# A change to a kernel

A Trainium2 kernel in Tile. Each change is traced through the code before it is run; then its result is given, and at the end why.

## The inputs

From the reference program:

~~~python
D_MODEL = 1024
BATCH = 1
SEQ = 1024
DEPTH = 1
SWA_Q_HEADS = 8
SWA_KV_HEADS = 2
SWA_GROUP = SWA_Q_HEADS // SWA_KV_HEADS
FOX_HEADS = 8
HEAD_DIM = D_MODEL // (SWA_Q_HEADS + FOX_HEADS)
D_SWA = SWA_Q_HEADS * HEAD_DIM
D_SWA_KV = SWA_KV_HEADS * HEAD_DIM
D_FOX = FOX_HEADS * HEAD_DIM
D_MIX = D_SWA + D_FOX
WINDOW = 128
BLOCK = 128
D_FF = 2816
MACARON = 0.5
ALPHA = (2.0 * DEPTH) ** 0.25
BETA = (8.0 * DEPTH) ** -0.25
LN_EPS = 1e-5
RMS_EPS = 1e-6
N_MODS = 9
IN_SPLITS = (D_SWA, D_SWA_KV, D_SWA_KV, D_FOX, D_FOX, D_FOX, FOX_HEADS)
D_IN = D_SWA + 2 * D_SWA_KV + 3 * D_FOX + FOX_HEADS
kernel_name = "hymba_swa_sink_fox_macaron_deepnorm_adaln"
_drawn_inputs = setup_inputs
def setup_inputs(seed: int = 0) -> dict:
    key = jax.random.key(seed)
    ks = jax.random.split(key, 32)
    f32 = jnp.float32
    L, D = DEPTH, D_MODEL
    nrm = lambda k, shape: jax.random.normal(k, shape, f32)
    x = nrm(ks[0], (BATCH, SEQ, D))
    c = nrm(ks[1], (BATCH, D))
    w_ada = nrm(ks[2], (L, D, N_MODS * D)) * (0.5 * D ** -0.5)
    b_ada = nrm(ks[3], (L, N_MODS * D)) * 0.01
    ffn1_w_gate = nrm(ks[4], (L, D, D_FF)) * D ** -0.5
    ffn1_w_up = nrm(ks[5], (L, D, D_FF)) * D ** -0.5
    ffn1_w_down = nrm(ks[6], (L, D_FF, D)) * (BETA * D_FF ** -0.5)
    w_q_a = nrm(ks[7], (L, D, D_SWA)) * D ** -0.5
    w_k_a = nrm(ks[8], (L, D, D_SWA_KV)) * D ** -0.5
    w_v_a = nrm(ks[9], (L, D, D_SWA_KV)) * (BETA * D ** -0.5)
    w_q_b = nrm(ks[10], (L, D, D_FOX)) * D ** -0.5
    w_k_b = nrm(ks[11], (L, D, D_FOX)) * D ** -0.5
    w_v_b = nrm(ks[12], (L, D, D_FOX)) * (BETA * D ** -0.5)
    w_f = nrm(ks[13], (L, D, FOX_HEADS)) * D ** -0.5
    w_in = jnp.concatenate([w_q_a, w_k_a, w_v_a, w_q_b, w_k_b, w_v_b, w_f], axis=-1)
    b_forget = 2.0 + 0.5 * nrm(ks[14], (L, FOX_HEADS))
    swa_sinks = 0.5 * nrm(ks[15], (L, SWA_Q_HEADS))
    grp_gain = 1.0 + 0.02 * nrm(ks[16], (L, D_MIX))
    w_out = nrm(ks[17], (L, D_MIX, D)) * (BETA * D_MIX ** -0.5)
    ffn2_w_gate = nrm(ks[18], (L, D, D_FF)) * D ** -0.5
    ffn2_w_up = nrm(ks[19], (L, D, D_FF)) * D ** -0.5
    ffn2_w_down = nrm(ks[20], (L, D_FF, D)) * (BETA * D_FF ** -0.5)
    ln1_g = 1.0 + 0.02 * nrm(ks[21], (L, D))
    ln1_b = 0.02 * nrm(ks[22], (L, D))
    ln2_g = 1.0 + 0.02 * nrm(ks[23], (L, D))
    ln2_b = 0.02 * nrm(ks[24], (L, D))
    ln3_g = 1.0 + 0.02 * nrm(ks[25], (L, D))
    ln3_b = 0.02 * nrm(ks[26], (L, D))
    return {"x": x, "c": c, "w_ada": w_ada, "b_ada": b_ada,
            "ffn1_w_gate": ffn1_w_gate, "ffn1_w_up": ffn1_w_up, "ffn1_w_down": ffn1_w_down,
            "w_in": w_in, "b_forget": b_forget, "swa_sinks": swa_sinks,
            "grp_gain": grp_gain, "w_out": w_out,
            "ffn2_w_gate": ffn2_w_gate, "ffn2_w_up": ffn2_w_up, "ffn2_w_down": ffn2_w_down,
            "ln1_g": ln1_g, "ln1_b": ln1_b, "ln2_g": ln2_g, "ln2_b": ln2_b,
            "ln3_g": ln3_g, "ln3_b": ln3_b}
def setup_inputs(seed=0):
    import zlib
    import numpy as np
    out = dict(_drawn_inputs(seed))
    spreads = {}
    factors = {'b_ada': 4.163,
     'swa_sinks': 6.107,
     'grp_gain': 16.62,
     'ln2_g': 2.862,
     'ln2_b': 2.816,
     'ln3_g': 7.774,
     'ln3_b': 7.832}
    for name, (base, spread) in spreads.items():
        noise = np.random.default_rng([zlib.crc32(name.encode()), seed]).standard_normal(out[name].shape)
        drawn = base * np.exp(spread * noise) if base else spread * noise
        out[name] = __import__('jax').numpy.asarray(drawn.astype(out[name].dtype))
    for name, factor in factors.items():
        out[name] = (out[name] * factor).astype(out[name].dtype)
    return out
~~~

## The kernel

This version passes the check below. Parts that the changes do not touch are left out, as marked.

~~~python
import math
import concourse.bass as bass
import concourse.tile as tile
from concourse import mybir
from concourse._compat import with_exitstack
F32 = mybir.dt.float32
F32R = mybir.dt.float32r
AF = mybir.ActivationFunctionType
ALU = mybir.AluOpType
PSUM = bass.MemoryType.PSUM
DRAM = bass.MemoryType.DRAM
P = 128
D = 1024
S = 1024
HT = 512
KD = D // P
NT = S // P
DFF = 2816
NF = DFF // P
NG = NF // 2
HD = 64
NH = 8
ALPHA = 2.0 ** 0.25
LN_EPS = 1e-5
RMS_EPS = 1e-6
BIG = 1e30
QS = 1.0 / math.sqrt(HD)
NV1 = 5 * HD
NV2 = 5 * HD + NH
TAIL = 2
LOOK = 1
SECOND = 3
EARLY = 3
RATIO = 1.25
RATIO2 = 0.3
KEEP = 8
RING = dict(h=(14, 8192), z=(4, 4096), q=(4, 4096), w=(6, 4096), u=(6, 2048), t=(7, 2048), b=(2, 4096))
BANK = dict(mm=3, o=1, y=2, tp=2)
@with_exitstack
def layer_kernel(ctx, tc, xT, x, c, adaT, adab, wg1, wu1, wd1, wqk, wv1, wv2, bf, sinks,
                 gain, wout, wg2, wu2, wd2, lnrow, lncol, consts, albias, out):
    nc = tc.nc
    V, A, G, T, DMA = nc.vector, nc.scalar, nc.gpsimd, nc.tensor, nc.sync
    sb = ctx.enter_context(tc.tile_pool(name="sb", bufs=1))
    ps = ctx.enter_context(tc.tile_pool(name="ps", bufs=1, space=PSUM))
    dr = ctx.enter_context(tc.tile_pool(name="dr", bufs=1, space=DRAM))
    uid = [0]
    def mk(pool, shape, dt, tag, bufs):
        uid[0] += 1
        return pool.tile(shape, dt, tag=tag, name=f"{tag}_{uid[0]}", bufs=bufs)
    def st(tag, shape, dt=F32):
        assert 4 * math.prod(shape[1:]) <= RING[tag][1], (tag, shape)
        return mk(sb, shape, dt, tag, RING[tag][0])
    def const(shape, name, dt=F32):
        return sb.tile(shape, dt, tag=name, name=name, bufs=1)
    def small(shape, tag, bufs=2):
        return mk(sb, shape, F32, "s_" + tag, bufs)
    def psum(tag):
        return mk(ps, [P, HT], F32, tag, BANK[tag])
    def dram(shape, name, dt=F32):
        return dr.tile(shape, dt, tag=name, name=name, bufs=1)
# ... lines 62 to 73 left out
    def mod(m):
        return modc[:, m * KD:(m + 1) * KD]
    def mod_b(m):
        return bcol[:, m * KD:(m + 1) * KD]
    def split(hi, lo, src):
        A.copy(hi, src)
        V.tensor_tensor(lo, src, hi.bitcast(F32), ALU.subtract)
    def mm3(o, lh, ll, rh, rl, start, stop):
        T.matmul(o, lh, rh, start=start, stop=False)
        T.matmul(o, lh, rl, start=False, stop=False)
        T.matmul(o, ll, rh, start=False, stop=stop)
    def halves(t):
        return [t[:, :HT], t[:, HT:]]
    def htiles():
        return [st("h", [P, 4, HT], F32R) for _ in range(2)]
    silu = st("b", [P, D])
    def ada_mul(w, j):
        m = j // KD
        s = 0.125 if m in (2, 8) else 0.5
        V.tensor_tensor_reduce(w, w, silu, scale=s, scalar=bcol[:, j:j + 1], op0=ALU.mult,
                               op1=ALU.add, accum_out=modc[:, j:j + 1])
    def ada_block(m, d):
        j = m * KD + d
        w = st("q", [P, D])
        DMA.dma_start(w, adaT[j * P:(j + 1) * P, :])
        ada_mul(w, j)
    gate_row = dram([3, KD, P], "gate_row")
    def gate_store(i, m):
        pt = psum("tp")
        T.transpose(pt[:KD, :P], mod(m), ident)
        r = small([32, P], "row", 1)[:KD]
        A.copy(r, pt[:KD, :P])
        DMA.dma_start(gate_row[i], r)
    def gate_load(i):
        g = st("b", [P, D])
        DMA.dma_start(g, gate_row[i].rearrange("a b -> (a b)").partition_broadcast(P))
        return g
    def rows2(i, scale=None, ring="h"):
        rr = [st("b", [P, D]) for _ in range(2)] if ring == "b" else [st("h", [P, 2, D])]
        rr = rr if ring == "b" else [rr[0][:, q] for q in range(2)]
        for q in range(2):
            DMA.dma_start(rr[q], lnrow[i + q].partition_broadcast(P))
            if scale is not None:
                A.mul(rr[q], rr[q], scale)
        return rr
    def ln_stats(src):
        s6 = small([P, 2, 6], "bn", 4)
        V.bn_stats(s6[:, 0], src[:, :HT])
        V.bn_stats(s6[:, 1], src[:, HT:])
        mv = small([P, 2], "mv", 4)
        V.bn_aggr(mv, s6)
        ve = small([P, 1], "ve", 4)
        V.tensor_scalar(ve, mv[:, 1:2], LN_EPS, None, op0=ALU.add)
        rs = small([P, 1], "rs", 4)
        G.tensor_tensor(rs, ve, nhalf[:, :1], ALU.pow)
        return mv, rs
    def ln_norm(src):
        mv, rs = ln_stats(src)
        V.tensor_scalar(src, src, mv[:, 0:1], rs, op0=ALU.subtract, op1=ALU.mult)
    def fold_mod(i, msh, msc, name):
        scc = const([P, KD], name + "_sc")
        shc = const([P, KD], name + "_sh")
        V.tensor_tensor(scc, lnc[:, 2 * i], mod(msc), ALU.mult)
        V.tensor_tensor(shc, lnc[:, 2 * i + 1], mod(msc), ALU.mult)
        V.tensor_tensor(shc, shc, mod(msh), ALU.add)
        return scc, shc
    def ht_chunk(zn, m, d, dst):
        pt = psum("tp")
        for k in range(4):
            T.transpose(pt[:, k * P:(k + 1) * P], zn[k][:, d * P:(d + 1) * P], ident)
        A.activation(dst, pt, AF.Identity, bias=m[1][:, d:d + 1], scale=m[0][:, d:d + 1])
    ANAMES = ("A11", "S1", "A12", "A22", "S2", "S3", "S4")
    aT = [dram([7, NG, P, HT], f"aT{i}") for i in range(2)]
    def a_store(ai, g, a):
        def store(n, src, eng=G):
            i = ANAMES.index(n)
            eng.dma_start(aT[ai][i:i + 2, g].rearrange("q p c -> p q c"), src.rearrange("p (q c) -> p q c", q=2))
# ... lines 151 to 178 left out
    def t_split(n, ops, d):
        if n not in ops:
            ops[n] = htiles()
        split(ops[n][0][:, d], ops[n][1][:, d], ops["s" + n, d])
    ORDER = (1, 6, 2, 5, 7, 3, 4)
    ORDER0 = (6, 5, 3, 7, 4)
    def w_ops(w, c, order=ORDER):
# ... lines 186 to 192 left out
        def put(name, src):
            o = st("w", [P, 2, 4 * P], F32R)
            split(o[:, 0], o[:, 1], src)
            res[name] = o
        src = {1: r[0, 0], 2: r[0, 1], 3: r[0, 1], 4: r.get((1, 1)), 7: r.get((1, 0))}
# ... lines 198 to 209 left out
    BOP = {1: "B11", 2: "B21", 3: "B22", 4: "T4", 5: "T1", 6: "T2", 7: "T3"}
    BANKS = "y mm y o mm y mm".split()
    def product(i, wo, ops, bank):
        p = psum(bank)
        w, (bh, bl) = wo[i], ops[BOP[i]]
        for d in range(4):
            ds = slice(d * P, (d + 1) * P)
            mm3(p, w[:, 0, ds], w[:, 1, ds], bh[:, d], bl[:, d], d == 0, d == 3)
        return p
    beside = []
    class Seven:
        def __init__(self, ops, use):
            self.ops, self.use, self.n, self.wo = ops, use, 0, {}
# ... lines 223 to 255 left out
    def gu_pair(ops):
        a = []
        def use_gate(j, hf, t):
            if not a:
                a.extend(st("z", [P, S]) for _ in range(2))
            s = halves(a[j])[hf]
            A.activation(s, t, AF.Tanh, scale=0.5)
            V.scalar_tensor_tensor(s, s, 1.0, t, op0=ALU.add, op1=ALU.mult)
        def use_up(j, hf, t):
            s = halves(a[j])[hf]
            V.tensor_tensor(s, s, t, ALU.mult)
        return a, Seven(ops, use_gate), Seven(ops, use_up)
    def gate_up(wg, wu, ops, ai, g0, wo, a=None, begun=()):
        ahead = list(begun)
        def order_of(s):
            return ORDER0 if s.n else ORDER
        def go(s):
            if s.n:
                s.use(0, 0, s.c11)
            s.run(order_of(s))
# ... lines 276 to 286 left out
    DOWN = (("A11", "B11"), ("A12", "B21"), ("S4", "B22"), ("S2", "T2"), ("S1", "T1"), ("S3", "T3"), ("A22", "T4"))
    PBANKS = ("tp tp y y", "mm mm mm o", "y y mm mm")
    def down(ai, wd, gate, alpha, load, steps_a, tail=TAIL):
# ... lines 290 to 323 left out
        def operands(an, bn, g, ring):
            if ring == "h":
                t = st("h", [P, 2, 2, HT], F32R)
                a, w = t[:, 0], t[:, 1]
            else:
                a, w = (st(q, [P, 2, HT], F32R) for q in (ring[0], ring[-1]))
            r = st("u", [P, HT])
            DMA.dma_start(r, aT[ai][ANAMES.index(an), g])
            split(a[:, 0], a[:, 1], r)
            split(w[:, 0], w[:, 1], weight(bn, g))
            return a, w
        def stash():
            return st("h", [P, 4, HT])
        def add_to(xt, k, n, s, eng=G):
            y = xt[k][:, cols[n]]
            eng.tensor_tensor(s, s, gate[:, cols[n]], ALU.mult)
            V.scalar_tensor_tensor(y, y, alpha, s, op0=ALU.mult, op1=ALU.add)
        def ring(i, g):
            if i < 4:
                return "zw"
            return "h" if (g >= NG - tail if i == 6 else i > 4 and g % 2 == 0) else "w"
        plan = [(i, g) for i in range(7) for g in range(NG)]
        made = []
        def get(i, g):
            while len(made) < min(i * NG + g + 1 + (LOOK if i < 5 else 3), len(plan)):
                j, h = plan[len(made)]
                made.append(operands(*DOWN[j], h, ring(j, h)))
            return made[i * NG + g]
        todo = []
        xs = []
        for i in range(7):
            banks = [psum(q) for q in PBANKS[2 if i == 6 and not ai else i % 2].split()]
            def mul(a, w, g, k):
                mm3(banks[k], a[:, 0, k * P:(k + 1) * P], a[:, 1, k * P:(k + 1) * P], w[:, 0], w[:, 1],
                    g == 0, g == NG - 1)
# ... lines 359 to 427 left out
    def weight_std(w, c, tag):
        res = []
        full = None if tag == "t" else [st(tag, [P, KD, P], F32R) for _ in range(2)]
        def load(k):
            r = st("u", [P, 4, P])
            DMA.dma_start(r, w[c, :, 4 * k:4 * k + 4, :])
            if full:
                hi, lo = (f[:, 4 * k:4 * k + 4] for f in full)
            else:
                hi, lo = (st(tag, [P, 4, P], F32R) for _ in range(2))
            split(hi, lo, r)
            res.extend((hi[:, d], lo[:, d]) for d in range(4))
        return res, load
    def weight_all(w, c, tag):
        res, load = weight_std(w, c, tag)
        load(0)
        load(1)
        return res
    def start_ffn1():
# ... lines 447 to 453 left out
        def fetch(d):
            if d < KD:
                ada[d] = st("h", [P, 2, D])
                for m in range(2):
                    j = m * KD + d
                    DMA.dma_start(ada[d][:, m], adaT[j * P:(j + 1) * P, :])
                hd.append(st("z" if d < 4 else "q", [P, S]))
                DMA.dma_start(hd[d], xT[d * P:(d + 1) * P, :])
        def modulation(d):
            if d < KD:
                for m in range(2):
                    ada_mul(ada[d][:, m], m * KD + d)
        fetch(0)
        modulation(0)
        for d in range(KD):
# ... lines 469 to 482 left out
            for hf in range(2):
                hi, lo = blk[d // 4, hf]
                split(hi[:, d % 4], lo[:, d % 4], halves(t)[hf])
            if d in (0, SECOND):
                if d == 0:
# ... lines 488 to 528 left out
    def more_ada():
        while rows_due:
            gate_store(*rows_due.pop(0))
        if rest:
            m, d = rest.pop(0)
            ada_block(m, d)
            if d == KD - 1 and m in (2, 5, 8):
                rows_due.append(((2, 5, 8).index(m), m))
# ... lines 537 to 541 left out
    def tok(t):
        return slice(t * P, (t + 1) * P)
    def load_x1(hf, k):
        zt = st("qz"[hf], [P, D])
        DMA.dma_start(zt, x[tok(hf * 4 + k), :])
        return zt
    def affine(zt, rows):
        V.tensor_tensor(zt, zt, rows[0], ALU.mult)
        V.tensor_tensor(zt, zt, rows[1], ALU.add)
    def park_zn(zt, hf, k, rows, park):
        affine(zt[k], rows)
        DMA.dma_start(park[tok(hf * 4 + k), :], zt[k])
    def ln_steps(zt, hf, m, dst, split_to, park=None):
        def norm(k):
            ln_norm(zt[k])
            if park is not None:
                DMA.dma_start(park[tok(hf * 4 + k), :], zt[k])
        def chunk(d):
            t = dst(d)
            ht_chunk(zt, m, d, t)
            split_to(d, t)
        return [lambda k=k: norm(k) for k in range(4)] + [lambda d=d: chunk(d) for d in range(KD)]
    def run_all(steps):
        for s in steps:
            s()
    h2 = {0: [], 1: []}
    def h2_split(hf):
        def f(d, t):
            if d % 4 == 0:
                h2[hf].append(htiles())
            hi, lo = h2[hf][d // 4]
            if d % 2:
                A.copy(hi[:, d % 4], t)
            else:
                V.tensor_copy(hi[:, d % 4], t)
            V.tensor_tensor(lo[:, d % 4], t, hi[:, d % 4].bitcast(F32), ALU.subtract)
        return f
    def h2c(hf, d):
        hi, lo = h2[hf][d // 4]
        return hi[:, d % 4], lo[:, d % 4]
    def t_tile(d):
        return st("t", [P, HT])
    mod2 = fold_mod(0, 3, 4, "m2")
    xa = []
    def steps1(z):
        xa.extend(z)
        s = ln_steps(z, 0, mod2, t_tile, h2_split(0))
        return [[f] for f in s[:4]] + [[]] * 3 + [[f] for f in s[4:]]
# ... lines 590 to 593 left out
    def wv_load(src, ncol):
        r = []
        for d0, nk in ((0, 3), (3, 3), (6, 2)):
            w = st("h", [P, 2, nk, ncol], F32R)
            for k in range(nk):
                s = st("u", [P, ncol])
                DMA.dma_start(s, src[:, d0 + k, :])
                A.copy(w[:, 0, k], s)
                G.tensor_tensor(w[:, 1, k], s, w[:, 0, k].bitcast(F32), ALU.subtract)
                r.append((w[:, 0, k], w[:, 1, k]))
        return r
# ... lines 605 to 609 left out
    for hf in range(2):
        for pz, (w, ncol) in enumerate(((wva, NV1), (wvb, NV2))):
            for k in range(4):
                t = hf * 4 + k
# ... lines 614 to 621 left out
                V.tensor_tensor(vs[:, :, HD:], pv, vs[:, :, :HD].bitcast(F32), ALU.subtract)
                DMA.dma_start(vd[pz * 5:pz * 5 + 5, tok(t), :].rearrange("h t c -> t h c"), vs.bitcast(F32))
                if pz:
                    V.tensor_tensor(fz[:, t], p[:, 5 * HD:NV2], bfb, ALU.add)
                if hf == 0:
                    if t or pz:
                        steps[3 + t + 4 * pz]()
                    if t == 3 and pz:
                        steps[11]()
                else:
                    park_zn((xa, xb)[pz], pz, k, r1, xpark[0])
    fa, fw, fl = (st("t", [P, NT, NH]) for _ in range(3))
    def flat(t):
        return t.rearrange("p a b -> p (a b)")
# ... lines 636 to 645 left out
    pc = psum("tp")
    T.matmul(pc[:, :64], upper, flat(fl), start=True, stop=True)
    V.tensor_copy(flat(fw), pc[:, :64])
    pc = psum("tp")
    T.matmul(pc[:, :64], ones, flat(fl), start=True, stop=True)
    V.tensor_copy(flat(fz), pc[:, :64])
    for t in range(1, NT):
# ... lines 653 to 686 left out
    def q_stack(ci, e, tag):
        s = st(tag, [P, S], F32R)
        for q in range(2):
            DMA.dma_start(s[q * HD:(q + 1) * HD].bitcast(F32), qkd[ci][q, e * HD:(e + 1) * HD, :])
        return s
    def k_stack(ci, e, tag):
        r = []
        for q in range(2):
            s = st(tag, [P, S], F32R)
            for i in range(2):
                DMA.dma_start(s[i * HD:(i + 1) * HD].bitcast(F32), qkd[ci][q, e * HD:(e + 1) * HD, :])
            r.append(s)
        return r
    def v_load(h0):
        v = st("h", [P, NT, 2, P], F32R)
        for e in range(2):
            DMA.dma_start(v[:, :, e].bitcast(F32), vd[h0 + e].rearrange("(t p) c -> p t c", p=P))
        return v
    rd_d = [dram([n, NT, P], f"rd{i}") for i, n in enumerate((4, 4, 2, 2, 2, 2))]
    ond = [dram([P, S], f"ond{i}") for i in range(8)]
    def recip_rows(den, n, dst):
        V.reciprocal(den, den)
        pt = psum("tp")
        T.transpose(pt[:n, :P], den, ident)
        r = small([32, P], "row", 1)[:n]
        A.copy(r, pt[:n, :P])
        DMA.dma_start(dst.rearrange("a b c -> (a b) c"), r)
    def normalise(on, src, ssq, rt):
        for e in range(2):
            DMA.dma_start(rt[e * HD:(e + 1) * HD, :],
                          src[e].rearrange("a b -> (a b)").partition_broadcast(HD))
        V.tensor_tensor(on, on, rt, ALU.mult)
        G.tensor_tensor(rt, on, on, ALU.mult)
        G.tensor_tensor(ssq, ssq, rt, ALU.add)
    def grp_rstd(ssq, name):
        r = const([P, NT], name)
        pt = psum("tp")
        for t in range(NT):
            T.matmul(pt[:, t:t + 1], ssq[:, tok(t)], ones[:, :1], start=True, stop=True)
        V.tensor_scalar(r, pt[:, :NT], 1.0 / 512, RMS_EPS, op0=ALU.mult, op1=ALU.add)
        G.tensor_tensor(r, r, nhalf[:, :NT], ALU.pow)
        return r
    def half_rows(e):
        return slice(e * HD, (e + 1) * HD), slice((1 - e) * HD, (2 - e) * HD)
    oa, filler = [], []
    late_c = {}
    zpark = dram([S, D], "zpark")
    credit = [0.0]
    def load_o(pair, src=None):
        o = st("h", [P, 2, S], F32R)
        if src is None:
            for n in range(2):
                r = st("u", [P, HT])
                DMA.dma_start(r, ond[pair][:, n * HT:(n + 1) * HT])
                split(o[:, 0, n * HT:(n + 1) * HT], o[:, 1, n * HT:(n + 1) * HT], r)
        else:
            split(o[:, 0], o[:, 1], src)
        return o
    def out_w(k, n):
        cs = slice(n * HT, (n + 1) * HT)
        r = st("u", [P, HT])
        DMA.dma_start(r, wout[k * P:(k + 1) * P, cs])
        V.scalar_tensor_tensor(r, r, gaincol[:, k:k + 1], late_c["g"][:, cs], op0=ALU.mult, op1=ALU.mult)
        w = st("w", [P, 2, HT], F32R)
        split(w[:, 0], w[:, 1], r)
        return w
    z2 = []
    def out_unit(os, ws, rst, t, zs):
        p = psum("y")
        for j in range(4):
            mm3(p, os[j][:, 0, tok(t)], os[j][:, 1, tok(t)], ws[j][:, 0], ws[j][:, 1], j == 0, j == 3)
        V.scalar_tensor_tensor(zs, p, rst[:, t:t + 1], zs, op0=ALU.mult, op1=ALU.add)
    def fill(cost):
        credit[0] += cost * RATIO
        while filler and credit[0] >= filler[0][0]:
            c, f = filler.pop(0)
            credit[0] -= c * (1.0 if c > 3 else RATIO / RATIO2)
            f()
    def due(n):
        while projected[0] < n:
            filler.pop(0)[1]()
    projected = [0]
    def add_proj():
        parts = []
        def run(k):
            if not k:
                parts.extend(proj())
            parts[k]()
            projected[0] += k
        filler.extend([(5.1, lambda: run(0)), (5.1, lambda: run(1))])
    def out_init():
        late_c["r"] = grp_rstd(ssq_a, "rA")
        late_c["g"] = gate_load(1)
        oa.extend(load_o(pr) for pr in range(4))
    def add_out(n):
        ws = []
        def run(t):
            if not t:
                ws.extend(out_w(k, n) for k in range(4))
            if n and t >= NT - KEEP:
                out_unit(oa, ws, late_c["r"], t, z2[t][:, HT:])
                return
            zs = st("u", [P, HT])
            DMA.dma_start(zs, xpark[0][tok(t), n * HT:(n + 1) * HT])
            out_unit(oa, ws, late_c["r"], t, zs)
            DMA.dma_start(zpark[tok(t), n * HT:(n + 1) * HT], zs)
        filler.extend((2.6, lambda t=t: run(t)) for t in range(NT))
    swa = {}
    def swa_init(g):
        r = "zq"[g]
        ks = k_stack(4, g, r)
        qs = [q_stack(2 * g + hh // 2, hh % 2, ("zzqq", "zzzz")[g][hh]) for hh in range(4)]
        ab = st("b", [P, 4, 256])
        DMA.dma_start(ab, albias[4 * g:4 * g + 4].rearrange("h p k -> p h k"))
        swa[g] = dict(ks=ks, qs=qs, ab=ab, mneg=small([P, 4, NT], "mneg"), den=small([P, 4, NT], "den4"))
    def swa_scores(g, i):
        if i == 0:
            swa_init(g)
        d = swa[g]
        ks, mneg, den, ab = d["ks"], d["mneg"], d["den"], d["ab"]
        if i % 2 == 0:
            d["sp", i // 2] = st("h", [P, 2, 4, 256])
        sp = d["sp", i // 2][:, i % 2]
        k0 = max(i - 1, 0) * P
        c0 = P if i == 0 else 0
        w = 256 - c0
        for hp in range(2):
            pp = psum("mm")
            for e in range(2):
                o = pp[:, e * 256:(e + 1) * 256]
                q = d["qs"][2 * hp + e][:, tok(i)]
                T.matmul(o, q, ks[0][:, k0:k0 + 256], start=True, stop=False)
                T.matmul(o, q, ks[1][:, k0:k0 + 256], start=False, stop=True)
            for e in range(2):
                hh = 2 * hp + e
                V.tensor_tensor_reduce(sp[:, hh, c0:], pp[:, e * 256:e * 256 + w], ab[:, hh, c0:], scale=1.0,
                                       scalar=nsink[:, 4 * g + hh:4 * g + hh + 1], op0=ALU.add, op1=ALU.min,
                                       accum_out=mneg[:, hh, i:i + 1])
                A.activation(sp[:, hh, c0:], sp[:, hh, c0:], AF.Exp, bias=mneg[:, hh, i:i + 1], scale=-1.0,
                             accum_out=den[:, hh, i:i + 1])
        fill(0.9)
    def swa_values(g, i):
        d = swa[g]
        sp = d["sp", i // 2][:, i % 2]
        if i == 0:
            d["on"] = st("h", [P, 2, S])
        on = d["on"]
        po = psum("o")
        js = [1] if i == 0 else [0, 1]
        for jj in js:
            pt = psum("tp")
            for hh in range(4):
                T.transpose(pt[:, tok(hh)], sp[:, hh, jj * P:(jj + 1) * P], ident)
            ph, pl = st("t", [P, HT], F32R), st("t", [P, HT], F32R)
            split(ph, pl, pt)
            vt = va[:, i - 1 + jj, g]
            T.matmul(po, vt, ph, start=jj == js[0], stop=False)
            T.matmul(po, vt, pl, start=False, stop=jj == 1)
        t = st("t", [P, 2, P])
        pv = po.rearrange("p (b e c) -> p b e c", b=2, e=2)
        for e in range(2):
            own, oth = half_rows(e)
            A.copy(t[own], pv[oth, :, e])
            V.tensor_tensor(on[own, :, tok(i)], pv[own, :, e], t[own], ALU.add)
        fill(1.6)
    def swa_finish(g):
        d = swa[g]
        mneg, den, on = d["mneg"], d["den"], d["on"]
        es = small([P, 4, NT], "es")
        for hh in range(4):
            A.activation(es[:, hh], mneg[:, hh], AF.Exp, bias=sinkb[:, 4 * g + hh:4 * g + hh + 1], scale=1.0)
        V.tensor_tensor(den, den, es, ALU.add)
        recip_rows(flat(den), 4 * NT, rd_d[g])
        rt = st("h", [P, 2, S])
        for pp in range(2):
            normalise(on[:, pp], rd_d[g][2 * pp:2 * pp + 2], ssq_a, rt[:, pp])
            DMA.dma_start(ond[2 * g + pp], on[:, pp])
    fox = {}
    def fox_init(pr, e):
        ring = "zq"[e]
        if e == 0:
            fox[pr] = dict(vp=v_load(2 * pr), den=small([P, 2, NT], "den2"))
        d = fox[pr]
        d["qs", e] = q_stack(5 + pr, e, ring)
        d["ks", e] = k_stack(9 + pr, e, ring)
        cb = d["cb", e] = st(ring, [P, S])
        DMA.dma_start(cb.rearrange("p (a b) -> p a b", a=NT), cum_d[:, 2 * pr + e, :].partition_broadcast(P))
    def fox_scores(pr, e, q0):
        def strip(i):
            if i == 7:
                fox_init(pr, e)
            d = fox[pr]
            if i == q0 + 3:
                if q0:
                    sa, sc = st("h", [P, 2, S]), st("h", [P, 2, S])
                    d["sp", e, q0] = {7: sa[:, 0], 6: sa[:, 1], 5: sc[:, 0], 4: sc[:, 1]}
                else:
                    sa = st("h", [P, 4, HT])
                    d["sp", e, q0] = {k: sa[:, k] for k in range(4)}
            qs, ks, cb, den = d["qs", e], d["ks", e], d["cb", e], d["den"]
            V.tensor_tensor(cb[:, tok(i)], cb[:, tok(i)], cmask, ALU.add)
            L = (i + 1) * P
            if L <= 512:
                segs = [(0, L)]
            elif L == 640:
                segs = [(0, 384), (384, 256)]
            else:
                segs = [(0, 512), (512, L - 512)]
            sp = d["sp", e, q0][i]
            m = None
            for k0, w in segs:
                pp = psum("mm")
                wm = max(w, 256)
                q = qs[:, tok(i)]
                T.matmul(pp[:, :wm], q, ks[0][:, k0:k0 + wm], start=True, stop=False)
                T.matmul(pp[:, :wm], q, ks[1][:, k0:k0 + wm], start=False, stop=True)
                mn = small([P, 1], "mneg1", 8)
                V.tensor_tensor_reduce(sp[:, k0:k0 + w], pp[:, :w], cb[:, k0:k0 + w], scale=1.0,
                                       scalar=3e38 if m is None else m, op0=ALU.add, op1=ALU.min,
                                       accum_out=mn)
                m = mn
            A.activation(sp[:, :L], sp[:, :L], AF.Exp, bias=m, scale=-1.0, accum_out=den[:, e, i:i + 1])
            fill(L / 1200)
        return [lambda i=i: strip(i) for i in range(q0 + 3, q0 - 1, -1)]
    def fox_values(pr, e, q0):
        own, oth = half_rows(e)
        s = {}
        def block(j):
            d = fox[pr]
            sps = d["sp", e, q0]
            if j == 0:
                s["o"] = psum("o")
            po = s["o"]
            i0 = max(j, q0)
            c0 = (i0 - q0) * P
            pt = psum("tp")
            for i in range(i0, q0 + 4):
                T.transpose(pt[:, tok(i - q0)], sps[i][:, tok(j)], ident)
            ph, pl = st("t", [P, HT], F32R), st("t", [P, HT], F32R)
            split(ph[:, c0:], pl[:, c0:], pt[:, c0:])
            vt = d["vp"][:, j, e]
            T.matmul(po[:, c0:], vt, ph[:, c0:], start=j == 0, stop=False)
            T.matmul(po[:, c0:], vt, pl[:, c0:], start=False, stop=j == q0 + 3)
            if j == q0 + 3:
                if "on" not in d:
                    d["on"] = st("h", [P, 2, S])
                on = d["on"][:, 0]
                t = st("t", [P, HT])
                A.copy(t[own], po[oth])
                V.tensor_tensor(on[own, q0 * P:q0 * P + HT], po[own], t[own], ALU.add)
            fill((HT - c0) * 3 / 2400)
        return [lambda j=j: block(j) for j in range(q0 + 4)]
    def fox_finish(pr):
        d = fox[pr]
        on, rt = d["on"][:, 0], d["on"][:, 1]
        recip_rows(flat(d["den"]), 2 * NT, rd_d[2 + pr])
        normalise(on, rd_d[2 + pr], ssq_b, rt)
        if pr < 3:
            DMA.dma_start(ond[4 + pr], on)
    def mix(a, b):
        na, nb = len(a), len(b)
        r = sorted([((k + 0.5) / na, 0, f) for k, f in enumerate(a)] + [((k + 0.5) / nb, 1, f) for k, f in enumerate(b)],
                   key=lambda x: x[:2])
        for x in r:
            x[2]()
    for _ in range(13):
        add_proj()
    due(3)
    va = v_load(8)
    ssq_a = st("b", [P, S])
    G.memset(ssq_a, 0.0)
    units = [(g, i) for g in range(2) for i in range(NT)]
    swa_scores(0, 0)
    for k, (g, i) in enumerate(units):
        if k + 1 < len(units):
            if units[k + 1] == (1, 0):
                due(5)
            swa_scores(*units[k + 1])
        swa_values(g, i)
        if i == NT - 1:
            swa_finish(g)
    ssq_b = st("b", [P, S])
    G.memset(ssq_b, 0.0)
    filler.append((0.0, lambda: out_init()))
    add_out(0)
    add_out(1)
    kept = filler[len(filler) - KEEP:]
    del filler[len(filler) - KEEP:]
    credit[0] = 0.0
    units = [(pr, e, q0) for pr in range(4) for e in range(2) for q0 in (4, 0)]
    due(7)
    for f in fox_scores(*units[0]):
        f()
    for k, u in enumerate(units):
        nxt = []
        if k + 1 < len(units):
            if units[k + 1][1:] == (0, 4):
                due(7 + 2 * units[k + 1][0])
            nxt = fox_scores(*units[k + 1])
        mix(fox_values(*u), nxt)
        if u[1:] == (1, 0):
            fox_finish(u[0])
    on_last = fox[3]["on"][:, 0]
    while filler:
        filler.pop(0)[1]()
    for t in range(0, NT, 2):
        zz = st("h", [P, 2, D])
        for k in (t, t + 1):
            if k < NT - KEEP:
                DMA.dma_start(zz[:, k - t], zpark[tok(k), :])
            else:
                DMA.dma_start(zz[:, k - t, :HT], zpark[tok(k), :HT])
                DMA.dma_start(zz[:, k - t, HT:], xpark[0][tok(k), HT:])
            z2.append(zz[:, k - t])
    for c, f in kept:
        f()
    rB = grp_rstd(ssq_b, "rB")
    ob = [load_o(4 + pr) for pr in range(3)] + [load_o(7, on_last)]
    mod3 = fold_mod(1, 6, 7, "m3")
    hd = []
    ops2 = {}
    def h3_dst(hf):
        def f(d):
            if hf == 0:
                hd.append(st("z" if d < 4 else "q", [P, S]))
            return halves(hd[d])[hf]
        return f
    def h3_split(hf):
        def f(d, t):
            n = "B%d%d" % (d // 4 + 1, hf + 1)
            if n[2] == "2":
                return
            if d % 4 == 0:
                ops2[n] = htiles()
            split(ops2[n][0][:, d % 4], ops2[n][1][:, d % 4], t)
        return f
    ws = [out_w(4 + k, 0) for k in range(4)]
    for t in range(NT):
        out_unit(ob, ws, rB, t, z2[t][:, :HT])
    ws = [out_w(4 + k, 1) for k in range(4)]
    for k in range(4):
        out_unit(ob, ws, rB, k, z2[k][:, HT:])
    run_all(ln_steps(z2[:4], 0, mod3, h3_dst(0), h3_split(0), xpark[1]))
    for k in range(4):
        out_unit(ob, ws, rB, 4 + k, z2[4 + k][:, HT:])
    early = []
    begun = [gu_pair(ops2), gu_pair(ops2)]
    for s, w, g, ring in ((begun[0][1], wg2, 0, "b"), (begun[0][2], wu2, 0, "b"), (begun[1][1], wg2, 1, "t"))[:EARLY]:
        s.wo.update(w_ops(w, 2 * g, (1, 2)))
        early.append(lambda s=s, ring=ring: s.run((1, 2), ring))
    wo2 = w_ops(wg2, 0, ORDER0)
    steps = ln_steps(z2[4:], 1, mod3, h3_dst(1), h3_split(1), xpark[1])
    run_all(steps[:8])
    run_all(steps[8:])
    run_all(early)
    for d in range(4):
        for n in ("T1", "T2"):
            t_sum(n, hd, ops2, d, V)
        t_split("T2", ops2, d)
    for d in range(4):
        t_split("T1", ops2, d)
        t_sum("T4", hd, ops2, d, G)
    ops2["B22"] = htiles()
    for d in range(4):
        split(ops2["B22"][0][:, d], ops2["B22"][1][:, d], halves(hd[d + 4])[1])
        t_sum("T3", hd, ops2, d, G)
    for n in ("T3", "T4"):
        for d in range(4):
            t_split(n, ops2, d)
    gate_up(wg2, wu2, ops2, 1, 0, wo2, begun=begun)
    r2 = []
    def load_x2(hf, k):
        if not r2:
            r2.extend(rows2(2, ALPHA))
        zs = st("qz"[hf], [P, D])
        DMA.dma_start(zs, xpark[1][tok(hf * 4 + k), :])
        affine(zs, r2)
        return zs
    r3 = []
    def final_a(zt):
        sc = {}
        def stats(k):
            if not r3:
                r3.extend(rows2(4))
            nb, rs = small([P, 1], "nb", 4), small([P, 1], "rs", 4)
            s1, s2, nm, ve = (q[:, j:j + 1] for q in [small([P, 2, 6], "bn", 4)[:, 0]] for j in range(4))
            A.activation(zt[k], zt[k], AF.Identity, accum_out=s1)
            V.tensor_scalar(nm, s1, -1.0 / D, None, op0=ALU.mult)
            A.activation(st("b", [P, D]), zt[k], AF.Square, bias=nm, accum_out=s2)
            V.tensor_scalar(ve, s2, 1.0 / D, LN_EPS, op0=ALU.mult, op1=ALU.add)
            G.tensor_tensor(rs, ve, nhalf[:, :1], ALU.pow)
            V.tensor_tensor(nb, nm, rs, ALU.mult)
            sc[k] = rs, nb
        def apply(k):
            rs, nb = sc[k]
            for cs in (slice(0, HT), slice(HT, D)):
                y = zt[k][:, cs]
                A.activation(y, y, AF.Identity, bias=nb, scale=rs)
                G.tensor_tensor(y, y, r3[0][:, cs], ALU.mult)
                G.tensor_tensor(y, y, r3[1][:, cs], ALU.add)
            G.dma_start(out[tok(k), :], zt[k])
        return [[lambda k=k: stats(k)] for k in range(4)] + [[lambda k=k: apply(k)] for k in range(4)]
    def final_b(zt):
        sc = {}
        def apply(k):
            mv, rs = sc[k]
            for n in range(2):
                cs = slice(n * HT, (n + 1) * HT)
                y = zt[k][:, cs]
                if k in (0, 1, 2) and n == 0:
                    nb = small([P, 1], "nb", 4)
                    V.scalar_tensor_tensor(nb, mv[:, 0:1], -1.0, rs, op0=ALU.mult, op1=ALU.mult)
                    A.activation(y, y, AF.Identity, bias=nb, scale=rs)
                    V.tensor_tensor(y, y, r3[0][:, cs], ALU.mult)
                    G.tensor_tensor(y, y, r3[1][:, cs], ALU.add)
                    continue
                V.scalar_tensor_tensor(y, y, mv[:, 0:1], r3[0][:, cs], op0=ALU.subtract, op1=ALU.mult)
                V.scalar_tensor_tensor(y, y, rs, r3[1][:, cs], op0=ALU.mult, op1=ALU.add)
                if k == 3:
                    DMA.dma_start(out[tok(4 + k), cs], y)
            if k < 3:
                DMA.dma_start(out[tok(4 + k), :], zt[k])
        for k in range(4):
            sc[k] = ln_stats(zt[k])
        for k in range(4):
            apply(k)
    final_b(down(1, wd2, gate_load(2), 1.0, load_x2, final_a, 7))
def _layout(inp):
    import numpy as np
    g = {k: np.asarray(v) for k, v in inp.items()}
    ca = np.ascontiguousarray
    def kxm(w):
        n = w.shape[1] // P
        return ca(w.reshape(KD, P, n, P).transpose(2, 1, 0, 3))
    def col(v):
        return ca(v.reshape(-1, P).T)
    w_in = g["w_in"][0]
    o = {}
    o["xT"] = ca(g["x"][0].T)
    o["x"] = ca(g["x"][0])
    o["c"] = ca(g["c"])
    o["adaT"] = ca(g["w_ada"][0].T)
    o["adab"] = col(g["b_ada"][0])
# ... lines 1130 to 1151 left out
def kernel(**inputs):
    import concourse.bacc as _bacc
    from concourse.bass_utils import run_bass_kernel_spmd as _run
    arrays = _layout(inputs)
    nc = _bacc.Bacc("TRN2", target_bir_lowering=False, num_devices=1)
    args = [nc.dram_tensor("in_" + k, a.shape, mybir.dt.from_np(a.dtype), kind="ExternalInput").ap()
            for k, a in arrays.items()]
    args.append(nc.dram_tensor("out_0", (S, D), F32, kind="ExternalOutput").ap())
    with tile.TileContext(nc) as tc:
        layer_kernel(tc, *args)
    r = _run(nc, [{"in_" + k: a for k, a in arrays.items()}], core_ids=[0])
    return r.results[0]["out_0"].reshape(1, S, D)
~~~

## The check

Each version is built for the chip and then run in the instruction-level simulator with its race detector on. The run must end, and the outputs must be finite and agree with the reference within bounds. A version can fail by a data race, a semaphore race, a deadlock, NaN or inf, wrong values, a read of memory that it has not written, or a refusal by the build. The simulator fills memory that was never written with NaN and refuses most reads of bytes that still belong to an earlier tile. Tile gives a tile its slot at its first write; tiles of one tag take their slots in the order in which the code first writes them, while other ready work may be reordered; a deadlock over slots is found when the kernel is built.

## Change 1, to the kernel above

~~~diff
--- before.py
+++ after.py
@@ -922,11 +922,19 @@
             pt = psum("tp")
             for i in range(i0, q0 + 4):
                 T.transpose(pt[:, tok(i - q0)], sps[i][:, tok(j)], ident)
-            ph, pl = st("t", [P, HT], F32R), st("t", [P, HT], F32R)
-            split(ph[:, c0:], pl[:, c0:], pt[:, c0:])
             vt = d["vp"][:, j, e]
-            T.matmul(po[:, c0:], vt, ph[:, c0:], start=j == 0, stop=False)
-            T.matmul(po[:, c0:], vt, pl[:, c0:], start=False, stop=j == q0 + 3)
+            if j < q0 + 3:
+                ph, pl = st("t", [P, HT], F32R), st("t", [P, HT], F32R)
+                split(ph[:, c0:], pl[:, c0:], pt[:, c0:])
+                T.matmul(po[:, c0:], vt, ph[:, c0:], start=j == 0, stop=False)
+                T.matmul(po[:, c0:], vt, pl[:, c0:], start=False, stop=False)
+            else:
+                pz = st("t", [P, 4, P], F32R)
+                G.memset(pz[:, 0], 0.0)
+                split(pz[:, 1], pz[:, 2], pt[:, c0:])
+                ov = po[:, 2 * P:].rearrange("p (a b) -> p a b", a=2)
+                T.matmul(ov, vt, pz[:, 0:2], start=False, stop=False)
+                T.matmul(ov, vt, pz[:, 0:3:2], start=False, stop=True)
             if j == q0 + 3:
                 if "on" not in d:
                     d["on"] = st("h", [P, 2, S])
~~~

### Trace

1. The diff has one hunk, inside `block(j)` of `fox_values`.
 - `vt = d["vp"][:, j, e]` now precedes the operand tiles.
 - For `j < q0 + 3` the old pair `ph`, `pl` (tag "t"), the split and two matmuls stay, with a literal `stop=False`.
 - For `j == q0 + 3` a single tile `pz` of shape `[P, 4, P]` F32R, tag "t", replaces the pair. `G.memset` fills quarter 0, and `split` fills quarters 1 and 2.
 - The last two matmuls write `ov`, columns 256 to 511 of the "o" bank, viewed as `[P, 2, P]`. Their moving operands are `pz[:, 0:2]` and `pz[:, 0:3:2]`.

2. First trips, q0 = 4. At j = 0, `i0 = max(0, 4) = 4` and c0 = 0. Four transposes fill pt columns 0 to 511. The first matmul has `start=j == 0`, which is true, and covers all 512 columns. The second adds `pl`. For j = 1 to 4, c0 remains 0. Previously `stop=j == q0 + 3` was false on every one of these trips, so the literal `False` changes nothing in this branch.

3. Middle trips, q0 = 4. j = 5 gives c0 = 128 and j = 6 gives c0 = 256. The j = 6 matmuls cover columns 256 to 511 and finish the sums of block i = 6, at columns 256 to 383. For q0 = 0 the corresponding trips are j = 1 with c0 = 128 and j = 2 with c0 = 256. Each has a full-width j = 0 trip before it.

4. Last trip. For q0 = 4, j = 7 and i0 = 7, so c0 = 3 * 128 = 384. For q0 = 0, j = 3 and c0 is again 384. `for i in range(i0, q0 + 4)` runs once and transposes into `pt[:, tok(3)]`, columns 384 to 511. The source of the split, `pt[:, c0:]`, is `[P, 128]`. It matches `pz[:, 1]` and `pz[:, 2]`, and every column of it was just written.

5. Does each product reach the right output column? `ov` holds group 0 = columns 256 to 383 and group 1 = columns 384 to 511. `pz[:, 0:2]` selects quarters 0 and 1, meaning zero then hi. `pz[:, 0:3:2]` selects quarters 0 and 2, meaning zero then lo. Group 0 therefore gains vt times zero twice, and group 1 gains vt times hi and vt times lo. These are the sums that the old 128-column matmuls made.

6. Could the extra columns disturb finished sums by overwriting instead of adding? The Trainium skill's PSUM page says a matmul without `first_mm` adds where the written bit is set. The full-width j = 0 matmul set the bits of all 512 columns, and no later `start=True` targets this bank before j = q0 + 3. The other transposes go to the separate "tp" banks. Group 0 is therefore kept plus zero.

7. Could zero times a stationary value give NaN? `v_load` fills both e halves over all t of `v`, and `vt` is one `[P, P]` slice of it. The same `vt` multiplies real probabilities in this trip, so a non-finite value there would already spoil the result. With a finite `vt` the added products are zeros.

8. Who writes quarter 0 and quarter 3 of `pz`? `G.memset(pz[:, 0], 0.0)` writes quarter 0, on all 128 partitions. Quarter 3 has no writer, but the slice `0:3:2` yields indices 0 and 2 only, and `0:2` yields 0 and 1. No read reaches quarter 3.

9. Size and slots of tag "t". The assertion computes 4 * 4 * 128 = 2048, equal to the ring's 2048 bytes, so it holds. The ring has 7 slots. The last trip formerly took three (`ph`, `pl`, `t`) and now takes two (`pz`, `t`). Demand falls and SBUF size does not grow. "o" stays at one bank and "tp" at two.

10. Can the new first writer cause a cycle? `pz` receives its slot at the Pool memset. That slot comes from an earlier "t" tile, whose readers are matmuls or the add after `A.copy(t[own], po[oth])`. All of these come earlier in the code and need nothing from `pz`. The Pool work inside `fill` follows the block's own instructions in code order. With seven slots and two live tiles, no wait leads back to the memset.

11. Ordering between engines. Pool writes quarter 0, ScalarE writes quarter 1 through `A.copy(hi, src)`, and VectorE writes quarter 2 after reading quarter 1 with `hi.bitcast(F32)`. TensorE reads all three. Tile tracks accesses per tile and generates the semaphores, so the first matmul waits for Pool and ScalarE and the second also for VectorE. The strided operand also includes quarter 0, which is a recorded read of the memset's region. When the slot is reused, the next writer waits for both matmuls through the tile's release.

12. The consumers of `po`. `A.copy(t[own], po[oth])` and the following add read all 512 columns after the last matmul, which now covers 256 to 511. The reads overlap its output, so the dependency exists, and earlier columns come from earlier matmuls on the in-order engine. ScalarE and VectorE read the bank after TensorE finishes, so no bank collision with TensorE arises.

13. Operand legality. Pool may write SBUF, and `pz` is in SBUF. The moving operand has partition dim 0 and later steps inside the row: 128 elements for the first, 256 for the second. The output is 256 fp32 columns of one bank, within the 512 limit. Output and moving shapes are both `[P, 2, P]`. `vt` and `pz` are both F32R, as before. Start addresses are multiples of 4 bytes.

14. Is a memset through an F32R view accepted? The printed F32R tiles are written by `A.copy` and subtraction under that dtype, or by DMA through `.bitcast(F32)`, while the printed memsets (`ssq_a`, `ssq_b`) are F32. The Trainium skill does not say whether a memset may have this dtype. Zero is exact in any float format, so the value is safe. Acceptance by the build remains the one open point.

15. The name `pz` also appears as an outer loop variable, but here it is local to `block`, and that loop has finished. `ph` and `pl` are not used after the branch. `j == q0 + 3` still allocates `d["on"]` as before.

16. Weighing. The values, written bits, initialised bytes, slots and cross-engine waits all close. The riskiest new access is the second matmul's `pz[:, 0:3:2]`, closed by `G.memset(pz[:, 0], 0.0)` and the lo write of `split`. The remaining doubt is a refusal of the F32R memset by the build. The forecast is a pass, with a build refusal as the main alternative.

Verdict before the run: it passes the check (chance of passing: 62 in 100).

### Result

The version was refused by the build.

~~~text
AssertionError: memset: ap has dtype dt.float32r, which MEMSET cannot write (the compiler back end fails NEFF generation with NCC_IXCG864, an ISA check); memset a float32 bitcast of the access pattern instead, ap.bitcast(dt.float32), which fills it with the constant's float32 bits (a float32r matmul truncates the low 12 mantissa bits of whatever the tile holds)
  line 994, in layer_kernel: mix(fox_values(*u), nxt)
  line 959, in mix: x[2]()
  line 946, in <lambda>: return [lambda j=j: block(j) for j in range(q0 + 4)]
  line 933, in block: G.memset(pz[:, 0], 0.0)
~~~

## Trying a fix

Step 14 left this point open and named a build refusal as the main alternative. The message refuses `G.memset(pz[:, 0], 0.0)`, line 933, because `pz` is float32r, which MEMSET cannot write. The repair must fill the same bytes through a float32 bitcast; `pz` stays F32R for the matmuls.

~~~diff
--- before.py
+++ after.py
@@ -931,5 +931,5 @@
             else:
                 pz = st("t", [P, 4, P], F32R)
-                G.memset(pz[:, 0], 0.0)
+                G.memset(pz[:, 0].bitcast(F32), 0.0)
                 split(pz[:, 1], pz[:, 2], pt[:, c0:])
                 ov = po[:, 2 * P:].rearrange("p (a b) -> p a b", a=2)
~~~

The memset now has dtype float32, the form the message asks for, and covers the same quarter 0 of `pz`. Zero survives truncation of the low 12 mantissa bits. Slots, sizes and waits are unchanged, and the kernel already bitcasts F32R tiles as DMA destinations. The risk left is a second refusal that the first hid, of the strided `pz[:, 0:3:2]` operand or of the two-group output `ov`. A pass is likely. Chance of passing: 84 in 100.

The patched version passed the check.

The run confirms that the build accepts the float32 view of `pz[:, 0]`. The strided `pz[:, 0:3:2]` and the two-group `ov` then passed together with it; the patched version was not run on a chip. The patch cures the fault: the same quarter is filled with zeros, and `pz` stays F32R for the matmuls. It adds no order and gives up no part of the change. It was step 16, not step 14, that named a build refusal as the main alternative. No other printed memset has an F32R operand.

## Why change 1 failed

The rule that decides the case comes from the message: MEMSET cannot write an access pattern of dtype float32r, which is an ISA check of the compiler back end. Before the change the last trip had no memset. Its operands `ph` and `pl` were written only by `split`, through a copy and a subtraction, and the two printed memsets, on `ssq_a` and `ssq_b`, take F32 tiles.

On a chip. The build refuses this version, so no program exists and nothing reaches a chip.

The trace in hindsight. Step 14 reached the right line and asked the right question, but left it open, and step 16 forecast a pass, with a build refusal as the main alternative. The printed code gave a hint: both printed memsets take tiles from `st("b", [P, S])` with the default F32, and DMA loads into F32R tiles use `.bitcast(F32)`, as in `v[:, :, e].bitcast(F32)`. The new line was the only printed memset on an F32R view. That hint is no proof; the message states the rule.

Step 13 ran through the legality of the new operands by memory, shape and alignment, but for dtype it looked only at the matmul pair `vt` and `pz`, not at the memset's output.

Step 10 says the readers of earlier "t" tiles are matmuls or the add. That is too narrow: `split` also reads `ph` on VectorE, through `hi.bitcast(F32)` in its subtraction. That read too comes earlier in the code, and the failure does not turn on it. Step 14's list of the writers of printed F32R tiles omits `V.tensor_copy(hi[:, d % 4], t)` in `h2_split`, which does not change the failure either.

To carry over. When a change adds a memset on a float32r tile, check the dtype of the access pattern that the memset writes: by the message, MEMSET refuses float32r and needs a float32 bitcast of it.
